# A change to a kernel

A Trainium2 kernel in Tile. Each change is traced through the code before it is run; then its result is given, and at the end why.

## The inputs

From the reference program:

~~~python
D_MODEL = 1024
BATCH = 1
SEQ = 1024
DEPTH = 2
CHUNK = 64
Q_BLOCK = 128
HEAD_DIM = 64
NEG_INF = -1e30
LN_EPS = 1e-5
RMS_EPS = 1e-6
MLA_HEADS = 8
MLA_Q_RANK = 384
MLA_KV_RANK = 256
MLA_NOPE = 64
MLA_ROPE = 32
MLA_V = 64
ROPE_THETA = 10000.0
SWA_HEADS = 8
SWA_KV_HEADS = 2
SWA_WINDOW = 128
SWA_LEFT_CHUNKS = SWA_WINDOW // CHUNK
FOX_HEADS = 8
CK_HEADS = 8
CK_LEFT_CHUNKS = 8
REL_MAX = 256
REL_TABLE = REL_MAX + CHUNK
D_FF = -(-8 * D_MODEL // (3 * 256)) * 256
DEEPNORM_ALPHA = (2 * DEPTH) ** 0.25
DEEPNORM_BETA = (8 * DEPTH) ** -0.25
AB_SPLITS = (MLA_Q_RANK, MLA_KV_RANK, MLA_ROPE, SWA_HEADS * HEAD_DIM, SWA_KV_HEADS * HEAD_DIM, SWA_KV_HEADS * HEAD_DIM)
CD_SPLITS = (FOX_HEADS * HEAD_DIM,) * 3 + (FOX_HEADS,) + (CK_HEADS * HEAD_DIM,) * 3
AB_MIX = MLA_HEADS * MLA_V + SWA_HEADS * HEAD_DIM
CD_MIX = (FOX_HEADS + CK_HEADS) * HEAD_DIM
kernel_name = 'hybrid_chunk_causal_mla_swa_fox_relpos_deepnorm'
_drawn_inputs = setup_inputs
def setup_inputs(seed: int = 0) -> dict:
    key = jax.random.key(seed)
    ks = jax.random.split(key, 20)
    ne, no = (DEPTH + 1) // 2, DEPTH // 2
    f32 = jnp.float32
    def normal(k, shape, scale):
        return jax.random.normal(k, shape, f32) * scale
    def gain(k, shape):
        return 1.0 + normal(k, shape, 0.02)
    return {
        'x': normal(ks[0], (BATCH, SEQ, D_MODEL), 1.0),
        'ab_w_in': normal(ks[1], (ne, D_MODEL, sum(AB_SPLITS)), D_MODEL ** -0.5),
        'ab_q_norm': gain(ks[2], (ne, MLA_Q_RANK)),
        'ab_w_uq': normal(ks[3], (ne, MLA_Q_RANK, MLA_HEADS * (MLA_NOPE + MLA_ROPE)), MLA_Q_RANK ** -0.5),
        'ab_kv_norm': gain(ks[4], (ne, MLA_KV_RANK)),
        'ab_w_ukv': normal(ks[5], (ne, MLA_KV_RANK, MLA_HEADS * (MLA_NOPE + MLA_V)), MLA_KV_RANK ** -0.5),
        'ab_sinks': normal(ks[6], (ne, SWA_HEADS), 0.5),
        'ab_w_out': normal(ks[7], (ne, AB_MIX, D_MODEL), DEEPNORM_BETA * AB_MIX ** -0.5),
        'cd_w_in': normal(ks[8], (no, D_MODEL, sum(CD_SPLITS)), D_MODEL ** -0.5),
        'cd_b_forget': jax.random.uniform(ks[9], (no, FOX_HEADS), dtype=f32, minval=1.0, maxval=5.0),
        'cd_rel_bias': normal(ks[10], (no, REL_TABLE, CK_HEADS), 0.2),
        'cd_w_out': normal(ks[11], (no, CD_MIX, D_MODEL), DEEPNORM_BETA * CD_MIX ** -0.5),
        'ln1_g': gain(ks[12], (DEPTH, D_MODEL)),
        'ln1_b': normal(ks[13], (DEPTH, D_MODEL), 0.02),
        'ffn_w_gate': normal(ks[14], (DEPTH, D_MODEL, D_FF), D_MODEL ** -0.5),
        'ffn_w_up': normal(ks[15], (DEPTH, D_MODEL, D_FF), D_MODEL ** -0.5),
        'ffn_w_down': normal(ks[16], (DEPTH, D_FF, D_MODEL), DEEPNORM_BETA * D_FF ** -0.5),
        'ln2_g': gain(ks[17], (DEPTH, D_MODEL)),
        'ln2_b': normal(ks[18], (DEPTH, D_MODEL), 0.02),
    }
def setup_inputs(seed=0):
    import zlib
    import numpy as np
    out = dict(_drawn_inputs(seed))
    spreads = {}
    factors = {'ab_q_norm': 8.0, 'ab_kv_norm': 8.0, 'ab_sinks': 74.785, 'cd_rel_bias': 8.0}
    for name, (base, spread) in spreads.items():
        noise = np.random.default_rng([zlib.crc32(name.encode()), seed]).standard_normal(out[name].shape)
        drawn = base * np.exp(spread * noise) if base else spread * noise
        out[name] = jnp.asarray(drawn.astype(out[name].dtype))
    for name, factor in factors.items():
        out[name] = (out[name] * factor).astype(out[name].dtype)
    return out
~~~

## The kernel

This version passes the check below. Parts that the changes do not touch are left out, as marked.

~~~python
import math
from contextlib import ExitStack
import numpy as np
import concourse.bass as bass
import concourse.tile as tile
from concourse import mybir
from concourse.masks import make_identity
from concourse._compat import with_exitstack
F32 = mybir.dt.float32
F32R = mybir.dt.float32r
AF = mybir.ActivationFunctionType
ALU = mybir.AluOpType
PSUM = bass.MemoryType.PSUM
DRAM = bass.MemoryType.DRAM
S = 1024
D = 1024
P = 128
KT = D // P
TT = S // P
HD = 64
FF = 2816
NF = FF // P
ALPHA = 4.0 ** 0.25
LN_EPS = 1e-5
RMS_EPS = 1e-6
NEG = -1e30
WC = 512
CFG = dict(gp=30, wrp=3, whp=6, sp=3, hp=6, bp=2, tp=11, pd=3, ps=2, pt=2, pv=1)
def fv(ap):
    return ap.bitcast(F32)
class Core:
    def __init__(self, ctx, tc):
        self.nc = nc = tc.nc
        self.tc = tc
        pool = lambda name, bufs, **kw: ctx.enter_context(tc.tile_pool(name=name, bufs=bufs, **kw))
        self.cp = pool("cp", 1)
        self.gp = pool("gp", CFG["gp"])
        self.wrp = pool("wrp", CFG["wrp"])
        self.whp = pool("whp", CFG["whp"])
        self.sp = pool("sp", CFG["sp"])
        self.hp = pool("hp", CFG["hp"])
        self.bp = pool("bp", CFG["bp"])
        self.tp = pool("tp", CFG["tp"])
        self.mp = pool("mp", 4)
        self.stp = pool("stp", 2)
        self.dp = pool("dp", 1, space=DRAM)
        self.pd = pool("pd", CFG["pd"], space=PSUM)
        self.ps = pool("ps", CFG["ps"], space=PSUM)
        self.pt = pool("pt", CFG["pt"], space=PSUM)
        self.pv = pool("pv", CFG["pv"], space=PSUM)
        self.n = 0
        self.wpool = True
        self.bank = 0
        self.ident = self.cp.tile([P, P], F32, name="ident")
        make_identity(nc, self.ident)
        self.mhalf = self.cp.tile([P, 1], F32, name="mhalf")
        nc.gpsimd.memset(self.mhalf, -0.5)
    def nm(self, s):
        self.n += 1
        return f"{s}_{self.n}"
    def g(self, dt=F32R):
        return self.gp.tile([P, 1024], dt, tag="g", name=self.nm("g"))
    def h(self, dt=F32R):
        return self.hp.tile([P, 1024], dt, tag="h", name=self.nm("h"))
    def w(self):
        return self.whp.tile([P, 2, WC], F32R, tag="wh", name=self.nm("wh"))
    def wflat(self):
        return self.w().rearrange("p l c -> p (l c)")
    def s(self):
        return self.sp.tile([P, 1024], F32, tag="s", name=self.nm("s"))
    def t(self):
        return self.tp.tile([P, 512], F32, tag="t", name=self.nm("t"))
    def b(self):
        return self.bp.tile([P, 1024], F32, tag="b", name=self.nm("b"))
    def m(self, w=1, tag="m"):
        return self.mp.tile([P, 8], F32, tag=tag, name=self.nm("m"))[:, 0:w]
    def psd(self):
        return self.pd.tile([P, 512], F32, tag="d", name=self.nm("pd"))
    def pss(self):
        return self.ps.tile([P, 512], F32, tag="s", name=self.nm("ps"))
    def pst(self):
        return self.pt.tile([P, 512], F32, tag="t", name=self.nm("pt"))
    def psv(self):
        return self.pv.tile([P, 512], F32, tag="v", name=self.nm("pv"))
    def split(self, hi, lo, src):
        self.nc.scalar.copy(hi, src)
        self.nc.vector.tensor_tensor(lo, src, fv(hi), op=ALU.subtract)
    def weight(self, src, cols, hl=None):
        raw = self.wrp.tile([P, WC], F32, tag="wr", name=self.nm("wr"))[:, 0:cols]
        if hl is None:
            hl = self.w()
        hl = hl[:, :, 0:cols]
        self.nc.sync.dma_start(raw, src)
        if self.wpool:
            self.nc.scalar.copy(hl[:, 0, :], raw)
            self.nc.gpsimd.tensor_tensor(hl[:, 1, :], raw, fv(hl[:, 0, :]), op=ALU.subtract)
        else:
            self.split(hl[:, 0, :], hl[:, 1, :], raw)
        return hl
    def ftile(self, src, tile=lambda: None):
        return [self.weight(src[i], 512, tile()) for i in range(2)]
    def mm3(self, out, stat, mov, first, last, more=False):
        for i, (a, c) in enumerate(((0, 0), (0, 1), (1, 0))):
            self.nc.tensor.matmul(out, stat[a], mov[c], start=first and i == 0, stop=last and i == 2, skip_group_check=more)
    def fproj(self, ws, xt, half):
        out = self.psd()
        for k in range(KT):
            hl = ws[k // 4]
            c = (k % 4) * P
            self.mm3(out, (hl[:, 0, c : c + P], hl[:, 1, c : c + P]), self.feat(xt, k, half), k == 0, k == KT - 1)
        return out
    def load_row_bcast(self, ap):
        t = self.b()
        self.nc.sync.dma_start(t, ap.partition_broadcast(P))
        return t
    def rstd(self, var, eps):
        r = self.m()
        self.nc.gpsimd.tensor_scalar(r, var, 1.0, eps, op0=ALU.mult, op1=ALU.add)
        r2 = self.m(1, "r2")
        self.nc.gpsimd.tensor_tensor(r2, r, self.mhalf, op=ALU.pow)
        return r2
    def ln_stats(self, y):
        nc = self.nc
        st = self.stp.tile([P, 2, 6], F32, tag="st", name=self.nm("st"))
        for i in range(2):
            nc.vector.bn_stats(st[:, i, :], y[:, i * 512 : i * 512 + 512])
        mv = self.m(2, "mv")
        nc.vector.bn_aggr(mv, st)
        return mv, self.rstd(mv[:, 1:2], LN_EPS)
    def ln_turn(self, y, xt, tt):
        nc = self.nc
        for q in range(2):
            p = self.pst()
            for k in range(4):
                c = (q * 4 + k) * P
                nc.tensor.transpose(p[:, k * P : k * P + P], y[:, c : c + P], self.ident)
            o = slice(tt % 4 * P, tt % 4 * P + P)
            for k in range(2):
                hi, lo = (x[q * 2 + k][tt // 4][:, :, o] for x in xt)
                self.split(hi, lo, p[:, k * 256 : k * 256 + 256].rearrange("p (k c) -> p k c", k=2))
    def ln_pipe(self, y, g, b, turn, done, short=(), sums=None):
        st = {}
        nc = self.nc
        def stats(i):
            if sums is None:
                mv, r = self.ln_stats(y[i])
                return mv[:, 0:1], -1.0, r
            ns = self.m(1, "ns")
            nc.vector.tensor_scalar(ns, sums[i][:, 0:1], sums[i][:, 1:2], -1.0 / D, op0=ALU.add, op1=ALU.mult)
            sq = self.m(1, "sq")
            nc.scalar.activation(self.h(F32), y[i], AF.Square, bias=ns, accum_out=sq)
            r = self.m()
            nc.gpsimd.tensor_scalar(r, sq, 1.0 / D, LN_EPS, op0=ALU.mult, op1=ALU.add)
            r2 = self.m(1, "r2")
            nc.gpsimd.tensor_tensor(r2, r, self.mhalf, op=ALU.pow)
            return ns, 1.0, r2
        def push(i):
            if 0 <= i - 1 < TT and i - 1 not in short:
                yt = y[i - 1]
                mean, sign, r = st[i - 1]
                nm = self.m(1, "nm")
                nc.vector.scalar_tensor_tensor(nm, mean, sign, r, op0=ALU.mult, op1=ALU.mult)
                nc.scalar.activation(yt, yt, AF.Identity, bias=nm, scale=r)
                nc.vector.tensor_tensor(yt, yt, g, op=ALU.mult)
            if i < TT:
                st[i] = stats(i)
            if i in short:
                yt = y[i]
                mean, sign, r = st[i]
                for op, s, row in ((ALU.subtract if sign < 0 else ALU.add, mean, g), (ALU.mult, r, b)):
                    for o in (slice(0, 512), slice(512, D)):
                        nc.vector.scalar_tensor_tensor(yt[:, o], yt[:, o], s, row[:, o], op0=op,
                                                       op1=ALU.mult if row is g else ALU.add)
                        if row is b:
                            done(i, yt[:, o], o)
            z = i - 2
            if 0 <= z < TT and z not in short:
                nc.vector.tensor_tensor(y[z], y[z], b, op=ALU.add)
                done(z, y[z])
                if turn is not None:
                    turn(z)
            if turn is not None and i - 1 in short:
                turn(i - 1)
        return push
    def new_xt(self):
        return [[[self.g().rearrange("p (k c) -> p k c", k=2) for _ in range(2)] for _ in range(KT // 2)] for _ in range(2)]
    @staticmethod
    def feat(xt, k, half):
        return tuple(x[k // 2][half][:, k % 2, :] for x in xt)
    @staticmethod
    def feat_tt(xt, k, tt):
        o = slice(tt % 4 * P, tt % 4 * P + P)
        return tuple(x[k // 2][tt // 4][:, k % 2, o] for x in xt)
    def blocks(self):
        return {}
    def block(self, xb, name):
        if name not in xb:
            homes = {"b22": (self.h, self.h), "t4": (self.h, self.g)}.get(name, (self.g, self.g))
            xb[name] = [[x().rearrange("p (k c) -> p k c", k=2) for _ in range(2)] for x in homes]
        return xb[name]
    def turn_block(self, xb, name, src, tt):
        self.bank = (self.bank + 1) % 4
        p = (self.pst, self.psv, self.pst, self.psd)[self.bank]()
        for k in range(4):
            self.nc.tensor.transpose(p[:, k * P : k * P + P], src[:, k * P : k * P + P], self.ident)
        o = slice(tt % 4 * P, tt % 4 * P + P)
        hi, lo = self.block(xb, name)
        for k in range(2):
            self.split(hi[k][:, :, o], lo[k][:, :, o], p[:, k * 256 : k * 256 + 256].rearrange("p (k c) -> p k c", k=2))
    def turn_blocks(self, y, xb):
        def turn(tt):
            for i in range(2):
                self.turn_block(xb, f"b{i + 1}{1 + tt // 4}", y[tt][:, i * 512 : i * 512 + 512], tt)
        return turn
    def turn_sums(self, xr_scr, xb, tt):
        nc = self.nc
        a, b = slice(0, 512), slice(512, D)
        x, z = (self.s() if tt % 2 == 0 else self.b() for _ in range(2))
        for r, i in ((x, tt - 4), (z, tt)):
            nc.sync.dma_start(r, xr_scr[i * P : i * P + P, :])
        t1, t2, t3 = (self.t() for _ in range(3))
        for name, o, p, q in (("t1", t1, z[:, a], x[:, a]), ("t2", t2, z[:, b], t1),
                              ("t3", t3, z[:, b], z[:, a]), ("t4", t2, x[:, b], t2)):
            nc.vector.tensor_tensor(o, p, q, op=ALU.subtract)
            self.turn_block(xb, name, o, tt)
    def ffn(self, xb, y, xr_scr, wgu, wd, lng, lnb, turn_next, done, scr):
        half = NF // 2
        lo, hi = slice(0, 512), slice(512, 1024)
        ops = [{} for _ in range(half)]
        for j in range(half):
            for n in ("a11", "a12", "a22", "s1", "s2", "s3", "s4", "t1", "t2", "t3", "t4"):
                ops[j][n] = scr(n, [P, 512])
            b = lambda i, o: wd[(j + i * half) * P : (j + i * half + 1) * P, o]
            ops[j].update(b11=b(0, lo), b12=b(0, hi), b21=b(1, lo), b22=b(1, hi))
        self.gate_up(xb, xr_scr, wgu, ops)
        return self.down(y, xr_scr, ops, lng, lnb, turn_next, done)
    def hilo(self, src, hl):
        self.split(hl[:, 0], hl[:, 1], src)
        return hl
    def gate_up(self, xb, xr_scr, wgu, ops):
        nc = self.nc
        half = NF // 2
        order = [j + i * half for j in range(half) for i in range(2)]
        big = lambda: self.g().rearrange("p (l c) -> p l c", l=2)
        add = lambda o, x, z: nc.vector.tensor_tensor(o, x, z, op=ALU.add)
        sub = lambda o, x, z: nc.vector.tensor_tensor(o, x, z, op=ALU.subtract)
        def load(f, i, j):
            raw = self.wrp.tile([P, WC], F32, tag="wr", name=self.nm("wr"))
            nc.sync.dma_start(raw, wgu[2 * f + i, j])
            return raw
        def prep(f, w):
            a11, a21, a22 = load(f, 0, 0), load(f, 1, 0), load(f, 1, 1)
            st = self.s()
            sa, sb = st[:, 0:512], st[:, 512:1024]
            w["a11"] = self.hilo(a11, self.w())
            add(sa, a21, a22)
            w["s1"] = self.hilo(sa, big())
            sub(sa, sa, a11)
            w["s2"] = self.hilo(sa, big())
            sub(sb, a11, a21)
            a12 = load(f, 0, 1)
            w["a12"] = self.hilo(a12, self.w())
            w["s3"] = self.hilo(sb, big())
            w["a22"] = self.hilo(a22, self.w())
            sub(sa, a12, sa)
            w["s4"] = self.hilo(sa, big())
            return w
        def down_sums(j):
            o = ops[j]
            r1, r2 = self.g(F32), self.g(F32)
            b11, b12, b21, b22 = (r[:, c] for r in (r1, r2) for c in (slice(0, 512), slice(512, 1024)))
            for t, n in ((b11, "b11"), (b12, "b12"), (b21, "b21"), (b22, "b22")):
                nc.sync.dma_start(t, o[n])
            sub(b11, b12, b11)
            sub(b12, b22, b12)
            sub(b22, b22, b11)
            sub(b21, b21, b22)
            for t, n in ((b11, "t1"), (b12, "t3"), (b22, "t2"), (b21, "t4")):
                nc.gpsimd.dma_start(o[n], t)
        kept = {}
        def hidden(f, h0, h1):
            o = ops[f % half]
            put = lambda n, t: nc.gpsimd.dma_start(o[n], t)
            if f < half:
                kept[f] = h0, h1
                put("a11", h0)
                s3 = self.t()
                sub(s3, h0, h1)
                put("s3", s3)
                return
            a11, a21 = kept.pop(f - half)
            put("a12", h0)
            put("a22", h1)
            add(a21, a21, h1)
            put("s1", a21)
            sub(a11, a21, a11)
            put("s2", a11)
            s4 = self.t()
            sub(s4, h0, a11)
            put("s4", s4)
        def product(p, w, name, first=True):
            hi, lo = self.block(xb, name)
            for k in range(4):
                c = slice(k * P, k * P + P)
                self.mm3(p, (w[:, 0, c], w[:, 1, c]), (hi[k // 2][:, k % 2], lo[k // 2][:, k % 2]), first and k == 0, k == 3, not first)
        def head(w):
            p1 = self.psd()
            product(p1, w["a11"], "b11")
            u = self.t()
            nc.scalar.copy(u, p1)
            return p1, u
        def gate0(w, p1):
            product(p1, w["a12"], "b21", first=False)
            g = self.t()
            nc.scalar.activation(g, p1, AF.Silu)
            return g
        def m6(w, u):
            p = self.pss()
            product(p, w["s2"], "t2")
            nc.vector.tensor_tensor(u, p, u, op=ALU.add)
        def tail(f, w, u, g):
            p = self.pst()
            product(p, w["s3"], "t3")
            u3 = self.t()
            nc.vector.tensor_tensor(u3, p, u, op=ALU.add)
            p5 = self.psd()
            product(p5, w["s1"], "t1")
            c22 = self.t()
            nc.vector.tensor_tensor(c22, p5, u3, op=ALU.add)
            p = self.pss()
            product(p, w["a22"], "t4")
            nc.vector.tensor_tensor(u3, p, u3, op=ALU.add)
            nc.vector.tensor_tensor(u3, u3, g, op=ALU.mult)
            product(p5, w["s4"], "b22", first=False)
            nc.vector.tensor_tensor(u, p5, u, op=ALU.add)
            nc.scalar.activation(u, u, AF.Silu)
            nc.vector.tensor_tensor(c22, c22, u, op=ALU.mult)
            hidden(f, u3, c22)
        def plain(p, w, i, half):
            b = [f"b{k}{1 + half}" for k in (1, 2)]
            product(p, w[f"a{i}1"], b[0])
            product(p, w[f"a{i}2"], b[1], first=False)
        def plain_half(w, half):
            p = self.psd()
            plain(p, w, 1, half)
            g = self.t()
            nc.scalar.activation(g, p, AF.Silu)
            p = self.pss()
            plain(p, w, 2, half)
            nc.vector.tensor_tensor(g, p, g, op=ALU.mult)
            return g
        pw = [{f"a{i + 1}{j + 1}": self.hilo(load(f, i, j), tile()) for i in range(2) for j in range(2)}
              for f, tile in zip(order, (self.w, big))]
        h0 = [plain_half(w, 0) for w in pw]
        h1 = plain_half(pw[0], 1)
        self.turn_sums(xr_scr, xb, 4)
        hidden(order[0], h0[0], h1)
        self.turn_sums(xr_scr, xb, 5)
        h1 = plain_half(pw[1], 1)
        nxt = prep(order[2], {})
        self.turn_sums(xr_scr, xb, 6)
        hidden(order[1], h0[1], h1)
        self.turn_sums(xr_scr, xb, 7)
        down_sums(0)
        for i, f in enumerate(order):
            if i < 2:
                continue
            w = nxt
            if i + 1 < NF:
                nxt = prep(order[i + 1], {})
            p1, u = head(w)
            m6(w, u)
            g = gate0(w, p1)
            if i % 2 == 1:
                down_sums(i // 2)
            tail(f, w, u, g)
    def down(self, y, xr_scr, ops, lng, lnb, turn_next, done):
        nc = self.nc
        n = NF // 2
        lo, hi = slice(0, 512), slice(512, 1024)
        add = lambda o, x, z: nc.vector.tensor_tensor(o, x, z, op=ALU.add)
        def parts(j, a, b, homes=None):
            raw = self.g(F32)
            nc.sync.dma_start(raw[:, lo], ops[j][a])
            nc.sync.dma_start(raw[:, hi], ops[j][b])
            h, l = (next(homes) if homes else self.wflat() for _ in range(2))
            self.split(h, l, raw)
            return h, l
        def mms(p, op, mt, first, last, more=False):
            h, l = op
            c = slice(mt * P, mt * P + P)
            self.mm3(p, (h[:, c], l[:, c]), (h[:, hi], l[:, hi]), first, last, more)
        def product(p, a, b, first=True, m=n):
            for j in range(m):
                op = parts(j, a, b)
                for mt in range(4):
                    mms(p[mt], op, mt, first and j == 0, j == n - 1, not first)
        bank_a = lambda: [self.psd(), self.psd(), self.psd(), self.psv()]
        bank_b = lambda: [self.pss(), self.pss(), self.pst(), self.pst()]
        pa, pb = bank_a(), bank_b()
        product(pa, "a11", "b11")
        us = [self.s() for _ in range(2)]
        u = [us[mt // 2][:, mt % 2 * 512 : mt % 2 * 512 + 512] for mt in range(4)]
        for mt in range(4):
            nc.scalar.copy(u[mt], pa[mt])
        product(pb, "s1", "t1")
        for tt in range(TT):
            y[tt] = self.g(F32)
            nc.sync.dma_start(y[tt], xr_scr[tt * P : tt * P + P, :])
            nc.scalar.mul(y[tt], y[tt], ALPHA)
        for mt in range(4):
            add(y[4 + mt][:, hi], pb[mt], y[4 + mt][:, hi])
        product(pa, "a12", "b21", first=False)
        for mt in range(4):
            add(y[mt][:, lo], pa[mt], y[mt][:, lo])
        product(pb, "s4", "b22", first=False)
        for mt in range(4):
            add(y[mt][:, hi], pb[mt], y[mt][:, hi])
        push = self.ln_pipe(y, self.load_row_bcast(lng), self.load_row_bcast(lnb), turn_next, done, (TT - 2, TT - 1))
        pa = bank_a()
        product(pa, "s2", "t2")
        for mt in range(4):
            add(u[mt], pa[mt], u[mt])
            add(y[mt][:, hi], u[mt], y[mt][:, hi])
        pb = bank_b()
        kept = 4
        homes = iter([self.h() for _ in range(6)] + [self.s().bitcast(F32R), self.g()])
        product(pb, "s3", "t3")
        last = [parts(j, "a22", "t4", homes) for j in range(n - kept, n)]
        for mt in range(4):
            push(mt)
        for mt in range(4):
            add(u[mt], pb[mt], u[mt])
            add(y[4 + mt][:, hi], u[mt], y[4 + mt][:, hi])
            add(y[4 + mt][:, lo], u[mt], y[4 + mt][:, lo])
        pa = bank_a()
        product(pa, "a22", "t4", m=n - kept)
        for mt in range(4):
            for j in range(kept):
                mms(pa[mt], last[j], mt, False, j == kept - 1)
            add(y[4 + mt][:, lo], pa[mt], y[4 + mt][:, lo])
            push(4 + mt)
        return push
class Row:
    def __init__(self, weight, pre, a, n, t, v, m):
        self.weight, self.pre, self.stages = weight, pre, (a, n, t, v, m)
def nop():
    pass
def chain(jobs):
    ready = jobs[0][0]()
    for i, (_, body) in enumerate(jobs):
        now, ready = ready, jobs[i + 1][0]() if i + 1 < len(jobs) else None
        yield from body(now)
def drain(gen):
    for _ in gen:
        pass
class Mixers(Core):
    def stream(self, groups):
        live = []
        def step(new, pump):
            if new is not None:
                live.insert(0, [new, 0])
                new.stages[0]()
            for age in (1, 2, 3, 4):
                if age == 2:
                    pump(0.5)
                for r in live:
                    if r[1] == age:
                        r[0].stages[age]()
            pump(1.0)
            for r in live:
                r[1] += 1
            while live and live[-1][1] > 4:
                live.pop()
        for make, fill, cost in groups:
            rows = make()
            total = sum(r.weight for r in rows)
            spent, due = [0.0], [0.0]
            def pump_to(x):
                while spent[0] < x:
                    c = next(fill, None)
                    if c is None:
                        spent[0] = float("inf")
                    else:
                        spent[0] += c
            for i, r in enumerate(rows):
                if i == 0:
                    r.pre()
                if i + 2 < len(rows):
                    rows[i + 2].pre()
                base, part = due[0], cost * r.weight / total
                step(r, lambda f: pump_to(base + part * f))
                due[0] = base + part
            if make is not groups[-1][0]:
                drain(fill)
        for _ in range(5):
            step(None, lambda f: None)
        drain(fill)
    def fproj_steps(self, ws, xt, half, nk, evac):
        out = self.psd()
        o = slice(half * 512, half * 512 + 512)
        for k in range(nk):
            hl = ws[k // 4]
            c = (k % 4) * P
            self.mm3(out, (hl[:, 0, c : c + P], hl[:, 1, c : c + P]), self.feat(xt, k, half), k == 0, k == nk - 1)
            if k % 2 == 1:
                yield 1.3
        evac(out, o)
        yield 0.0
    def tok_steps(self, xt, tt, ws, n, evac):
        p = self.psd()[:, 0:n]
        nk = len(ws)
        for k in range(nk):
            self.mm3(p, self.feat_tt(xt, k, tt), ws[k], k == 0, k == nk - 1)
            if k % 2 == 1:
                yield 6 * n / 2400.0
        evac(p, tt)
        yield 0.0
    def out_weights(self, wo, kts, j0, j1, tile):
        ws = []
        for j in range(j0, j1):
            n, k = j // 4, kts[j % 4]
            ws.append(self.weight(wo[k * P : k * P + P, n * 512 : n * 512 + 512], 512, tile().rearrange("p (l c) -> p l c", l=2)))
        return ws
    def out_proj(self, o_scr, x_src, ws, kts, y, push=None, more=None, sums=None):
        nc = self.nc
        load = lambda tt: self.weight(o_scr[tt, :, kts[0] : kts[-1] + 1, :].rearrange("p k c -> p (k c)"), 512)
        nxt = load(0)
        if more is not None:
            ws = ws + more()
        for tt in range(TT):
            oh, nxt = nxt, load(tt + 1) if tt + 1 < TT else None
            if x_src is not None:
                nc.sync.dma_start(y[tt], x_src[tt * P : tt * P + P, :])
            for n in range(2):
                o = slice(n * 512, n * 512 + 512)
                p = self.psd()
                for i in range(4):
                    c = slice(i * P, i * P + P)
                    w = ws[n * 4 + i]
                    self.mm3(p, (oh[:, 0, c], oh[:, 1, c]), (w[:, 0], w[:, 1]), i == 0, i == 3)
                    if i % 2 == 1:
                        yield 1.3
                if x_src is not None:
                    nc.vector.scalar_tensor_tensor(y[tt][:, o], y[tt][:, o], ALPHA, p, op0=ALU.mult, op1=ALU.add)
                else:
                    if n == 0:
                        sums[tt] = self.m(2, "sm")
                    nc.vector.tensor_tensor_reduce(out=y[tt][:, o], in0=p, in1=y[tt][:, o], scale=1.0, scalar=0.0,
                                                   op0=ALU.add, op1=ALU.add, accum_out=sums[tt][:, n : n + 1])
            if push is not None:
                push(tt)
    def attention_rows(self, pre, qk, bias, vt, scale, lo_kb, store):
        nc = self.nc
        rows = []
        for j in range(TT // 2):
            pair = {}
            for qi in range(2):
                rows.append(self.attention_row(pre if j + qi == 0 else nop, qk, bias, vt, scale, lo_kb, store, j, qi, pair))
        return rows
    def attention_row(self, pre, qk, bias, vt, scale, lo_kb, store, j, qi, pair):
        nc = self.nc
        i = 2 * j + qi
        first, last = lo_kb(2 * j), 2 * j + 1
        k0 = lo_kb(i)
        nkb = i - k0 + 1
        w = nkb * P
        st = {}
        def a():
            sb = st["s"] = self.s()
            cuts = [0, w] if w <= 512 else [0, ((nkb + 1) // 2) * P, w]
            m = -3.0e38
            for x, y in zip(cuts[:-1], cuts[1:]):
                p = self.pss()[:, 0 : y - x]
                qk(p, i, k0 * P + x, y - x)
                m0, m = m, self.m(1, "mx")
                in1 = bias(i, k0 * P + x, y - x, w - x)
                nc.vector.tensor_tensor_reduce(out=sb[:, x:y], in0=p, in1=in1, scale=1.0, scalar=m0,
                                               op0=ALU.add, op1=ALU.max, accum_out=m)
            neg = self.m(1, "neg")
            nc.vector.tensor_scalar(neg, m, -scale, 1.0, op0=ALU.mult, op1=ALU.mult)
            sm = st["sm"] = self.m(1, "sm")
            nc.scalar.activation(sb[:, 0:w], sb[:, 0:w], AF.Exp, bias=neg, scale=scale, accum_out=sm)
        def n():
            sb, rc = st["s"], self.m(1, "rc")
            nc.vector.reciprocal(rc, st["sm"])
            nc.gpsimd.tensor_scalar(sb[:, 0:w], sb[:, 0:w], rc, 1.0, op0=ALU.mult, op1=ALU.mult)
        def t():
            sb = st["s"]
            for g in range(first // 4, last // 4 + 1):
                if g not in pair:
                    pair[g] = [self.h().rearrange("p (k q) -> p k q", q=256) for _ in range(2)]
                b0, b1 = max(4 * g, k0), min(4 * g + 4, i + 1)
                z0, z1 = max(4 * g, first), min(4 * g + 4, last + 1)
                q = slice(qi * P, qi * P + P)
                for zz in ((z0, min(b0, z1)), (max(b1, z0), z1)):
                    if zz[1] > zz[0]:
                        for x in pair[g]:
                            nc.gpsimd.memset(fv(x[:, zz[0] - 4 * g : zz[1] - 4 * g, q]), 0.0)
                if b1 <= b0:
                    continue
                tp = self.pst()
                for kb in range(b0, b1):
                    nc.tensor.transpose(tp[:, (kb - b0) * P : (kb - b0) * P + P],
                                        sb[:, (kb - k0) * P : (kb - k0) * P + P], self.ident)
                src = tp[:, 0 : (b1 - b0) * P].rearrange("p (k q) -> p k q", q=P)
                dst = slice(b0 - 4 * g, b1 - 4 * g)
                self.split(pair[g][0][:, dst, q], pair[g][1][:, dst, q], src)
        def v():
            pv = st["pv"] = self.psv()[:, 0:256]
            c = 0
            for kb in range(first, last + 1):
                for l in range(2):
                    nc.tensor.matmul(pv, vt(kb), pair[kb // 4][l][:, kb % 4, :], start=c == 0,
                                     stop=c == 2 * (last + 1 - first) - 1)
                    c += 1
        def m():
            self.merge(st["pv"], 256, lambda o: store(j * 256, o), scale != 1.0)
        return Row(1.0 + nkb, pre, a, n, t, v if qi else nop, m if qi else nop)
    def merge(self, pv, w, store, spare=False):
        t = self.t()
        self.nc.scalar.copy(t[0:HD, 0:w], pv[HD:P])
        o = self.t()
        if spare:
            self.nc.scalar.copy(o[0:HD, 0:w], pv[0:HD])
            self.nc.gpsimd.tensor_tensor(o[0:HD, 0:w], o[0:HD, 0:w], t[0:HD, 0:w], op=ALU.add)
        else:
            self.nc.vector.tensor_tensor(o[0:HD, 0:w], pv[0:HD], t[0:HD, 0:w], op=ALU.add)
        store(o[0:HD, 0:w])
    def o_dst(self, o_scr, kt, row, q0, nq):
        a = o_scr[q0 // P : q0 // P + nq // P, row : row + HD, kt, :]
        return a.rearrange("t p c -> p t c")
    def qk64(self, qt, ql, kt):
        nc = self.nc
        def f(p, i, c, w):
            q = slice(i * P, i * P + P)
            nc.tensor.matmul(p, qt[:, q], kt[:, c : c + w], start=True, stop=False)
            nc.tensor.matmul(p, ql[:, q], kt[:, c : c + w], start=False, stop=True)
        return f
    def pair_jobs(self, xt, wqk, i0, out, open_ln=None):
        nc = self.nc
        tiles = {}
        def q_evac(p, o):
            if "q" not in tiles:
                tiles["q"] = out["q"] = [self.g() for _ in range(4)]
                for ql, r in zip(tiles["q"][2:], (0, HD)):
                    nc.gpsimd.memset(fv(ql[HD - r : P - r, :]), 0.0)
            for t, ql, r in zip(tiles["q"][:2], tiles["q"][2:], (0, HD)):
                nc.scalar.mul(t[r : r + HD, o], p[r : r + HD], 0.125)
                nc.sync.dma_start(fv(t[HD - r : P - r, o]), fv(t[r : r + HD, o]))
                nc.vector.scalar_tensor_tensor(ql[r : r + HD, o], p[r : r + HD], 0.125, fv(t[r : r + HD, o]),
                                               op0=ALU.mult, op1=ALU.subtract)
        def k_evac(p, o):
            if "k" not in tiles:
                tiles["k"] = out["k"] = [self.g() for _ in range(2)]
            for t, r in zip(tiles["k"], (0, HD)):
                nc.scalar.copy(t[r : r + HD, o], p[r : r + HD])
                nc.vector.tensor_tensor(t[HD - r : P - r, o], p[r : r + HD], fv(t[r : r + HD, o]), op=ALU.subtract)
        def body(evac):
            def f(ws):
                for half in range(2):
                    yield from self.fproj_steps(ws, xt, half, KT, evac)
            return f
        if open_ln is not None:
            def both(ws):
                for half in range(2):
                    yield from self.fproj_steps(ws[0], xt, half, KT, q_evac)
                    yield from self.fproj_steps(ws[1], xt, half, KT, k_evac)
                    if half == 0:
                        open_ln(TT)
                        open_ln(TT + 1)
            return [(lambda: (self.ftile(wqk[i0]), self.ftile(wqk[i0 + 1])), both)]
        return [(lambda: self.ftile(wqk[i0]), body(q_evac)), (lambda: self.ftile(wqk[i0 + 1]), body(k_evac))]
    def v_jobs(self, xt, load, out):
        def evac(p, tt):
            if tt % 4 == 0:
                for q in range(2):
                    out.setdefault(q, []).append(self.g().rearrange("p (t h d) -> p t h d", t=4, h=2))
            for q in range(2):
                t = out[q][tt // 4][:, tt % 4]
                self.split(t[:, :, 0:HD], t[:, :, HD:P], p[:, q * P : q * P + P].rearrange("p (h d) -> p h d", d=HD))
        def body(ws):
            for tt in range(TT):
                yield from self.tok_steps(xt, tt, ws, 256, evac)
        return [(load, body)]
    def v_weights(self, src, nchunk):
        ws = [self.weight(src[i], 512) for i in range(nchunk)]
        return [(w[:, 0, c : c + 256], w[:, 1, c : c + 256]) for w in ws for c in (0, 256)]
    def mixer_cd(self, xt, wqk, wv, wf, bf, relb, o_scr, c_scr, out_early, open_ln):
# ... lines 690 to 692 left out
        def proj(n):
            jobs = []
            if n % 2 == 0:
                g = n // 2
                jobs += self.v_jobs(xt, lambda: self.v_weights(wv[g * 4 : g * 4 + 4], 4), vs[g])
            return self.pair_jobs(xt, wqk, 2 * n, qk[n], open_ln if n == 0 else None) + jobs
        def gate(w):
            st["cq"] = self.forget_gate(xt, w, bf, c_scr)
            yield 0.0
        first = proj(0)
        drain(chain(first[:1] + [(lambda: self.weight(wf, 64), gate)] + first[1:]))
        def make(n):
            def rows():
                typ, pair = n // 4, n % 4
                r = []
                for hh in range(2):
                    head = pair * 2 + hh
                    bt = {}
                    if typ == 0:
                        def pre(bt=bt, head=head):
                            bt[0] = self.b()
                            nc.sync.dma_start(bt[0], c_scr[head : head + 1, :].partition_broadcast(P))
                        bias = self.fox_bias(bt, st["cq"], head)
                        lo = lambda i: 0
                    else:
                        def pre(bt=bt, head=head):
                            bt[0] = self.b()
                            nc.sync.dma_start(bt[0][:, 0:640], relb[head])
                            nc.gpsimd.memset(bt[0][0:HD, 576:640], NEG)
                            nc.gpsimd.memset(bt[0][HD:P, 0:HD], NEG)
# ... lines 723 to 730 left out
            return rows
        cost = lambda n: 34.0 if n == 7 else 20.8 + (20.8 if n % 2 == 1 else 0.0)
        self.stream([(make(n), chain(proj(n + 1)) if n < 7 else out_early(), cost(n)) for n in range(8)])
    def fox_bias(self, bt, cq, head):
        nc = self.nc
        def f(i, c, w, rest):
            t = self.t()[:, 0:w]
            if c + w < (i + 1) * P:
                nc.scalar.activation(t, bt[0][:, c : c + w], AF.Identity, bias=cq[:, i, head : head + 1], scale=-1.0)
            else:
                nc.gpsimd.tensor_scalar(t, bt[0][:, c : c + w], -1.0, cq[:, i, head : head + 1], op0=ALU.mult, op1=ALU.add)
                nc.gpsimd.affine_select(out=t[:, w - P : w], in_=t[:, w - P : w], pattern=[[-1, P]],
                                        compare_op=ALU.is_ge, fill=NEG, base=0, channel_multiplier=1)
            return t
        return f
    def forget_gate(self, xt, w, bf, c_scr):
        nc = self.nc
        z = self.cp.tile([P, 8, 8], F32, name="fz")
        bfb = self.cp.tile([P, 8], F32, name="bfb")
# ... lines 750 to 756 left out
        t = self.pst()
        for tt in range(TT):
            nc.tensor.transpose(t[:, tt * 8 : tt * 8 + 8], fT[0:8, tt * P : tt * P + P], self.ident[0:8, 0:8])
        nc.vector.tensor_tensor(z, t[:, 0:64].rearrange("p (t h) -> p t h", h=8),
# ... lines 761 to 789 left out
        cq = self.cp.tile([P, 8, 8], F32, name="cq")
        t = self.pst()
        for tt in range(TT):
            nc.tensor.transpose(t[:, tt * 8 : tt * 8 + 8], cT[0:8, tt * P : tt * P + P], self.ident[0:8, 0:8])
        nc.vector.tensor_copy(cq, t[:, 0:64].rearrange("p (t h) -> p t h", h=8))
        return cq
    def swa_kv(self, xt, wqs, sinks, w):
        nc = self.nc
        sk = self.cp.tile([P, 8], F32, name="sk")
        nc.sync.dma_start(sk, sinks.partition_broadcast(P))
        nsk = self.cp.tile([P, 8], F32, name="nsk")
# ... lines 801 to 830 left out
        def evac(pr):
            def f(p, o):
                if len(out) < 2 * pr + 2:
                    out.extend(self.g() for _ in range(2))
                for z in range(2):
                    t = out[pr * 2 + z]
                    pz = p[z * HD : z * HD + HD]
                    nc.scalar.mul(t[hr, o], pz, 0.125)
                    nc.vector.scalar_tensor_tensor(t[lr, o], pz, 0.125, fv(t[hr, o]), op0=ALU.mult, op1=ALU.subtract)
            return f
        def body(pr):
            def f(ws):
                for half in range(2):
                    yield from self.fproj_steps(ws, xt, half, KT, evac(pr))
            return f
        return [(lambda pr=pr: self.ftile(wqs[2 + g * 2 + pr]), body(pr)) for pr in range(2)]
    def swa_rows(self, g, qs, swab, o_scr):
        bt = {}
        def pre():
            bt[0] = self.b().rearrange("p (h k) -> p h k", k=256)
            self.nc.sync.dma_start(bt[0], swab[g])
        return [self.swa_row(g, i, qs, bt, pre if i == 0 else nop, o_scr) for i in range(TT)]
    def swa_row(self, g, i, qs, bt, pre, o_scr):
        nc = self.nc
# ... lines 855 to 861 left out
        def a():
            sb = st["s"] = self.s().rearrange("p (h k) -> p h k", k=256)
            mx = self.m(4, "mx")
            for hp in range(2):
                p = self.pss().rearrange("p (h k) -> p h k", k=256)
                for z in range(2):
                    h = hp * 2 + z
                    nc.tensor.matmul(p[:, z, 0:kw], qs[h][:, q], kk[g][:, ks], start=True, stop=False)
                    nc.tensor.matmul(p[:, z, 0:kw], qs[h][:, q], kl[g][:, ks], start=False, stop=True)
                for z in range(2):
                    h = hp * 2 + z
# ... lines 873 to 882 left out
        def n():
            sb, es, sm, rc = st["s"], st["es"], st["sm"], self.m(4, "rc")
            nc.vector.tensor_tensor(sm, sm, es, op=ALU.add)
            nc.vector.reciprocal(rc, sm)
            for h in range(4):
                nc.gpsimd.tensor_scalar(sb[:, h, 0:kw], sb[:, h, 0:kw], rc[:, h : h + 1], 1.0, op0=ALU.mult, op1=ALU.mult)
        def t():
            sb = st["s"]
            pt = st["pt"] = [self.h().rearrange("p (k c) -> p k c", c=512) for _ in range(2)]
            for kb in range(nkb):
                tp = self.pst()
                for h in range(4):
                    nc.tensor.transpose(tp[:, h * P : h * P + P], sb[:, h, kb * P : kb * P + P], self.ident)
                self.split(pt[0][:, kb, :], pt[1][:, kb, :], tp)
        def v():
            pv = st["pv"] = self.psv()
            for kb in range(nkb):
                for l in range(2):
                    nc.tensor.matmul(pv, vs[g][:, k0 + kb, :], st["pt"][l][:, kb, :],
                                     start=kb + l == 0, stop=kb == nkb - 1 and l == 1)
        def m():
            def store(o):
                ov = o.rearrange("d (a b q) -> d b a q", a=2, b=2)
                for par in range(2):
                    nc.sync.dma_start(o_scr[i, par * HD : par * HD + HD, 4 + g * 2 : 6 + g * 2, :], ov[:, par])
            self.merge(st["pv"], 512, store)
        return Row(1.0, pre, a, n, t, v, m)
    def latent_jobs(self, xt, wcq, wkv, rope_t, cq_scr, kv_scr, kr_scr):
        nc = self.nc
        tab = self.cp.tile([P, 2, 8, 16], F32, name="ropet")
        nc.sync.dma_start(tab, rope_t)
        def weights(src, cols):
            hl = [self.weight(src[k], cols, None if k < 4 else self.g().rearrange("p (l c) -> p l c", l=2)) for k in range(KT)]
            return [(w[:, 0], w[:, 1]) for w in hl]
        def kv_evac(p, tt):
# ... lines 918 to 927 left out
            self.rms_store(p[:, 0:256], 256, kv_scr[tt])
            pend.append((kp, tt))
            if len(pend) > 1:
                kr_out()
        def kr_out():
            kp, tt = pend.pop(0)
            t = self.pst()[:, 0:P]
            nc.tensor.transpose(t, kp[:, 0:P], self.ident)
            kt = self.t().bitcast(F32R).rearrange("p (l c) -> p l c", l=2)[:, :, 0:P]
            self.split(kt[:, 0], kt[:, 1], t)
            for l in range(2):
                nc.sync.dma_start(kr_scr[l, :, tt * P : tt * P + P], fv(kt[:, l]))
        pend = []
        def cq_body(ws):
            for tt in range(TT):
                yield from self.tok_steps(xt, tt, ws, 384, lambda p, tt: self.rms_store(p, 384, cq_scr[tt]))
        def kv_body(ws):
            for tt in range(TT):
                yield from self.tok_steps(xt, tt, ws, 288, kv_evac)
            kr_out()
        return [(lambda: weights(wcq, 384), cq_body), (lambda: weights(wkv, 288), kv_body)]
    def rms_store(self, p, n, dst):
        nc = self.nc
        c = self.t()[:, 0:n]
        ss = self.m(1, "ss")
        nc.scalar.activation(c, p, AF.Square, accum_out=ss)
        r = self.m()
        nc.gpsimd.tensor_scalar(r, ss, 1.0 / n, RMS_EPS, op0=ALU.mult, op1=ALU.add)
        r2 = self.m(1, "r2")
        nc.gpsimd.tensor_tensor(r2, r, self.mhalf, op=ALU.pow)
        nc.vector.tensor_scalar(c, p, r2, 1.0, op0=ALU.mult, op1=ALU.mult)
        nc.sync.dma_start(dst, c)
    def mla(self, cq_scr, kv_scr, kr_scr, qr_scr, gains, wuq, wuk, wuv, rope_f, o_scr):
        nc = self.nc
        gn = self.cp.tile([P, 5], F32, name="gains")
# ... lines 963 to 966 left out
        def prep():
# ... lines 968 to 971 left out
            ckt = st["ck"] = [[pairs()] for _ in range(2)]
            for tt in range(TT):
                c = self.g(F32)
                nc.sync.dma_start(c[:, 0:384], cq_scr[tt])
# ... lines 976 to 991 left out
            for half in range(2):
                pp = []
                for i in range(2):
                    yield from self.fproj_steps(w[i], cqt, half, 3, lambda p, o: pp.append(p))
                o = slice(half * 512, half * 512 + 512)
                for r, (a, b, op) in enumerate(((cs, sn, ALU.subtract), (sn, cs, ALU.add))):
# ... lines 998 to 1006 left out
        def pair_jobs(n):
            def body(key, nk, rope):
                def f(w):
                    ct = st["c" + key]
                    dst = qk[n][key] = [[self.g() for _ in range(2)] for _ in range(2)]
                    rope(dst)
                    def evac(p, o):
                        for z in range(2):
                            r = slice(z * HD, z * HD + HD)
                            self.split(dst[z][0][r, o], dst[z][1][r, o], p[r])
                    for half in range(2):
                        yield from self.fproj_steps([w], ct, half, nk, evac)
                return f
            def q_rope(d):
                for l in range(2):
                    for r in range(2):
                        src = qr_scr[l, r, n * 32 : n * 32 + 32, :]
                        nc.sync.dma_start(fv(d[0][l][HD + r * 32 : HD + r * 32 + 32, :]), src)
                        nc.sync.dma_start(fv(d[1][l][r * 32 : r * 32 + 32, :]), src)
            def k_rope(d):
                for l in range(2):
                    nc.sync.dma_start(fv(d[0][l][HD:P, :]), kr_scr[l, HD:P, :])
                    nc.sync.dma_start(fv(d[1][l][0:HD, :]), kr_scr[l, 0:HD, :])
            jobs = [(lambda: self.weight(wuq[n], 384), body("q", 3, q_rope)), (lambda: self.weight(wuk[n], 256), body("k", 2, k_rope))]
            if n % 2 == 0:
                g = n // 2
                def v_body(ws):
                    return self.v_jobs(st["ck"], None, vs[g])[0][1](ws)
                jobs.append((lambda: self.v_weights(wuv[g : g + 1], 1), v_body))
            return jobs
        def make(n):
            def rows():
                r = []
                if not zb:
                    zb.append(self.b())
                    nc.gpsimd.memset(zb[0][:, 0:640], 0.0)
                    nc.gpsimd.memset(zb[0][0:HD, 576:640], NEG)
                for hh in range(2):
                    def f(p, i, c, w, q=qk[n]["q"][hh], k=qk[n]["k"][hh]):
                        self.mm3(p, (q[0][:, i * P : i * P + P], q[1][:, i * P : i * P + P]),
                                 (k[0][:, c : c + w], k[1][:, c : c + w]), True, True)
                    bias = lambda i, c, w, rest: zb[0][:, 640 - w : 640] if rest == w else zb[0][:, 0:w]
                    vt = lambda kb, v=vs[n // 2][n % 2], hh=hh: v[kb // 4][:, kb % 4, hh, :]
                    dst = lambda q0, o, hh=hh: nc.sync.dma_start(self.o_dst(o_scr, n, hh * HD, q0, 256),
# ... lines 1051 to 1055 left out
    def mixer_ab(self, xt, w0, a, scr, o_scr, out_early):
        cq_scr, kv_scr = scr("cq_scr", [TT, P, 384]), scr("kv_scr", [TT, P, 256])
        kr_scr, qr_scr = scr("kr_scr", [2, P, S]), scr("qr_scr", [2, 2, P, S])
        self.swa_kv(xt, a["ab_f"], a["sinks"], w0)
# ... lines 1060 to 1062 left out
        def fill0():
            yield from chain(self.latent_jobs(xt, a["ab_cq"], a["ab_kv"], a["rope_t"], cq_scr, kv_scr, kr_scr)
                             + self.swa_q_jobs(1, xt, a["ab_f"], q1))
        def fill1():
            yield from prep()
            yield from chain(pair_jobs(0))
        groups = [(lambda: self.swa_rows(0, q0, a["swab"], o_scr), fill0(), 76.0),
                  (lambda: self.swa_rows(1, q1, a["swab"], o_scr), fill1(), 38.0)]
        for n in range(4):
            groups.append((make(n), chain(pair_jobs(n + 1)) if n < 3 else out_early(), (13.0, 18.2, 13.0, 34.0)[n]))
        self.stream(groups)
@with_exitstack
def tile_hybrid_trunk(ctx, tc, x, xT, ab_f, ab_cq, ab_kv, uq, uk, uv, gains, sinks, ab_wo, cd_f, cd_v, cd_wf, bf, relb, cd_wo,
# ... lines 1076 to 1078 left out
    scr = lambda name, shape: c.dp.tile(shape, F32, name=c.nm(name))
# ... lines 1080 to 1091 left out
    for layer in range(layers):
        o_scr = scr(f"o_scr{layer}", [TT, P, KT, P])
        y = [None] * TT
        wo = cd_wo if layer else ab_wo
        early, late = ([0, 1, 2, 3], [4, 5, 6, 7]) if layer else ([4, 5, 6, 7], [0, 1, 2, 3])
        late_ws = []
        def out_early(y=y, o_scr=o_scr, x_src=x_src, wo=wo, early=early, late=late, late_ws=late_ws):
            y[:] = [c.g(F32) for _ in range(TT)]
            yield from c.out_proj(o_scr, x_src, c.out_weights(wo, early, 0, 8, c.g), early, y)
            late_ws.extend(c.out_weights(wo, late, 0, 5, c.g))
        if layer == 0:
            c.mixer_ab(xt, w0, a, scr, o_scr, out_early)
        else:
            c.mixer_cd(xt, cd_f, cd_v, cd_wf, bf, relb, o_scr, scr("c_scr", [8, S]), out_early, open_ln)
        xr_scr = scr(f"xr_scr{layer}", [S, D])
        xb = c.blocks()
        lng, lnb = c.load_row_bcast(ln1g[layer]), c.load_row_bcast(ln1b[layer])
        sums = {}
        push = c.ln_pipe(y, lng, lnb, c.turn_blocks(y, xb), lambda tt, yt, o=slice(0, D), xr_scr=xr_scr: nc.gpsimd.dma_start(xr_scr[tt * P : tt * P + P, o], yt), (3, TT - 1), sums)
        drain(c.out_proj(o_scr, None, late_ws, late, y, push, lambda: c.out_weights(wo, late, 5, 8, lambda: c.s().bitcast(F32R)), sums))
        push(TT)
        push(TT + 1)
        y2 = [None] * TT
        if layer == layers - 1:
            done = lambda tt, yt, o=slice(0, D): nc.sync.dma_start(out[tt * P : tt * P + P, o], yt)
            xt = turn = x_src = None
        else:
            x_src = scr("x_scr", [S, D])
            done = lambda tt, yt, o=slice(0, D), x_scr=x_src: nc.gpsimd.dma_start(x_scr[tt * P : tt * P + P, o], yt)
            made = []
            def turn(tt, made=made, y2=y2):
                if not made:
                    made.append(c.new_xt())
                c.ln_turn(y2[tt], made[0], tt)
        open_ln = c.ffn(xb, y2, xr_scr, wgu[layer], wd[layer], ln2g[layer], ln2b[layer], turn, done, scr)
        if turn is not None:
            xt = made[0]
    open_ln(TT)
    open_ln(TT + 1)
def _ftiles(w):
    k, f = w.shape
    n = max(1, k // 512)
    return w.reshape(n, k // P // n, P, f // P, P).transpose(3, 0, 2, 1, 4).reshape(f // P, n, P, k // n)
def _rows(w, per):
    k, f = w.shape
    return w.reshape(k // P // per, per, P, f).transpose(0, 2, 1, 3).reshape(k // P // per, P, per * f)
def _layout(i):
# ... lines 1139 to 1185 left out
    r["rope_f"] = np.stack([np.tile(t.T, (8, 1)) for t in (cos, sin)])
    return r
_ARGS = ["x", "xT", "ab_f", "ab_cq", "ab_kv", "uq", "uk", "uv", "gains", "sinks", "ab_wo", "cd_f", "cd_v", "cd_wf", "bf", "relb",
         "cd_wo", "ln1g", "ln1b", "wgu", "wd", "ln2g", "ln2b", "swab", "rope_t", "rope_f"]
def kernel(**inputs):
# ... lines 1191 to 1195 left out
    for name in _ARGS:
        v = np.ascontiguousarray(lay[name])
        arrays[f"in_{name}"] = v
        args.append(nc.dram_tensor(f"in_{name}", v.shape, mybir.dt.from_np(v.dtype), kind="ExternalInput").ap())
    args.append(nc.dram_tensor("out_x", (S, D), F32, kind="ExternalOutput").ap())
    with tile.TileContext(nc, schedule_with_timeline_sim=True) as tc:
        tile_hybrid_trunk(tc, *args)
    r = _run(nc, [arrays], core_ids=[0])
    return r.results[0]["out_x"].reshape(1, S, D)
~~~

## The check

Each version is built for the chip and then run in the instruction-level simulator with its race detector on. The run must end, and the outputs must be finite and agree with the reference within bounds. A version can fail by a data race, a semaphore race, a deadlock, NaN or inf, wrong values, a read of memory that it has not written, or a refusal by the build. The simulator fills memory that was never written with NaN and refuses most reads of bytes that still belong to an earlier tile. Tile gives a tile its slot at its first write; tiles of one tag take their slots in the order in which the code first writes them, while other ready work may be reordered; a deadlock over slots is found when the kernel is built.

## Change 1, to the kernel above

~~~diff
--- before.py
+++ after.py
@@ -390,8 +390,9 @@
             h, l = op
             c = slice(mt * P, mt * P + P)
             self.mm3(p, (h[:, c], l[:, c]), (h[:, hi], l[:, hi]), first, last, more)
-        def product(p, a, b, first=True, m=n):
+        def product(p, a, b, first=True, m=n, between=lambda j: None):
             for j in range(m):
+                between(j)
                 op = parts(j, a, b)
                 for mt in range(4):
                     mms(p[mt], op, mt, first and j == 0, j == n - 1, not first)
@@ -416,7 +417,9 @@
         product(pb, "s4", "b22", first=False)
         for mt in range(4):
             add(y[mt][:, hi], pb[mt], y[mt][:, hi])
-        push = self.ln_pipe(y, self.load_row_bcast(lng), self.load_row_bcast(lnb), turn_next, done, (TT - 2, TT - 1))
+        turns = []
+        put_off = None if turn_next is None else lambda tt: turns.append(tt) if tt < 3 else turn_next(tt)
+        push = self.ln_pipe(y, self.load_row_bcast(lng), self.load_row_bcast(lnb), put_off, done, (2, 3, 6, 7))
         pa = bank_a()
         product(pa, "s2", "t2")
         for mt in range(4):
@@ -434,7 +437,7 @@
             add(y[4 + mt][:, hi], u[mt], y[4 + mt][:, hi])
             add(y[4 + mt][:, lo], u[mt], y[4 + mt][:, lo])
         pa = bank_a()
-        product(pa, "a22", "t4", m=n - kept)
+        product(pa, "a22", "t4", m=n - kept, between=lambda j: turn_next(turns.pop(0)) if turns and j % 2 == 1 else None)
         for mt in range(4):
             for j in range(kept):
                 mms(pa[mt], last[j], mt, False, j == kept - 1)
~~~

### Trace

1. Hunks in order.
 - Hunk 1: `product` gains `between=lambda j: None`, called before `parts(j, a, b)`. It touches no buffer by itself.
 - Hunk 2: a `turns` list and a `put_off` wrapper that records turns 0, 1, 2 and forwards the rest. `short` in `ln_pipe` grows from (6, 7) to (2, 3, 6, 7), so rows 2 and 3 use the half-row vector form.
 - Hunk 3: the a22/t4 product replays recorded turns at odd j. This touches the pst banks, the g slots of `new_xt`, and PE order between matmuls of open groups in `pa`.

2. Hunk 1, other callers: the six other products pass no `between`, so the default returns None. In the changed call m = 11 - 4 = 7, so j is 0..6 and the odd values are 1, 3, 5. That gives three pops for at most three recorded turns.

3. Hunk 2, `push` by hand with TT = 8.
 - push(0): stats 0. push(1): normalise 0, stats 1.
 - push(2): normalise 1, stats 2, short row 2 written and stored; z = 0 gets b, `done`, `turn(0)`, giving [0].
 - push(3): i-1 = 2 is short, so no normalise; stats 3, short row 3; z = 1 gets b, `done`, `turn(1)`; then `i - 1 in short` gives `turn(2)`, so [0, 1, 2].
 - push(4): stats 4; z = 2 is skipped; `turn(3)` goes straight through.
 - push(5): normalise 4, stats 5; z = 3 skipped.
 - push(6): normalise 5, stats 6, short 6, z = 4 finished and turned.
 - push(7): stats 7, short 7, z = 5 turned, then turn(6). push(8): turn(7). push(9): nothing.
 Each row is normalised once, stored once and turned once.

4. Is the short form the same value for rows 2 and 3? `sums` is None here, so sign = -1.0 and mean = `mv[:, 0:1]`. The first pass is (y - mean)·g, the second (that·r) + b, equal to the long form up to rounding. Both halves take `o`, and both `done` lambdas accept `o`. Operands are fp32 SBUF tiles on the vector engine with [P, 1] scalars, as rows 6 and 7 use.

5. Are rows 2 and 3 complete at their push? Low halves got `pa` after a12/b21; high halves got s1-free `add(y[mt][:, hi], pb[mt], ...)` and then `u[mt]` after s2/t2. Correction: for rows 0..3 the s4/b22 add on `pb` follows the s1 part, which itself went into rows 4..7 and stays accumulated in `pb`. All these writes precede `push(mt)`, so completion is unchanged.

6. Does any write hit y[0..2] between recording and replay? After push(3) the code writes only `y[4 + mt]` and `u[mt]`. push(4) normalises nothing of rows 0..2. The `done` DMAs only read y. The replayed transposes therefore read final rows, through `y2[tt]`, the same list filled in `down`.

7. Hunk 3, replay order: turn 0 before j = 1, turn 1 before j = 3, turn 2 before j = 5, then turn 3 in push(4) after the mt = 0 tail. `made` is filled at turn 0 and `xt = made[0]` is read after `ffn` returns. Half 0 gets columns 0..511 from turns 0..3, half 1 from turns 4..7, so no xt column stays unwritten.

8. Do transposes break the open accumulation? `pa` holds pd ×3 and pv ×1; `ln_turn` takes `self.pst()` from pt. Per the Trainium skill's PSUM page, a start clears bits only in the bank it targets, so the open groups keep theirs. The start stays at j = 0 and the stop at the kept j = 3.

9. Can pt slots lock? `pb[2]` and `pb[3]` occupy both pt slots until `add(u[mt], pb[mt], ...)`. Turns 0..2 now follow those adds in code. Each pst tile of turns 0..3 frees after its two `split` pairs, which need no result of the open `pa` groups. Turn 3 depends on row 3 alone. No cycle appears.

10. The g slots, 30: y takes 8, xt half 0 takes 8 at turn 0, one home takes 1, so 17 plus raws during the product. Half 1 starts at turn 4 (push 6), reaching 25 plus nothing new from `parts`. Raws of `parts` free after their split into whp, whose readers are the matmuls just ahead. Keeping y[0..2] longer does not raise this.

11. Small tags: short rows release mv, r2 at once and take no "nm" tile; st and mp pressure falls. The g and b rows stay live until push(9), as both b slots did before.

12. Last layer: `turn_next` None gives `put_off` None; `turns` is empty, so the conditional never calls `turn_next`. The `else lambda` parses with its own inner conditional as intended.

13. Omitted parts of `tile_hybrid_trunk` do not bear on these lines. The riskiest access is the deferred transpose of y[0..2] among open `pa` groups; `p = self.pst()` and the absence of later writes to these rows close it. The forecast is that the version passes.

Verdict before the run: it passes the check (chance of passing: 93 in 100).

### Result

The version passed the check. It also gave the right result on a Trainium2 chip.

## Why change 1 passed

A near version read memory that it had not written, or went out of bounds:

~~~text
RuntimeError: Attempt to read data for sbuf tensor g_2463_11463 (id: 1762) accessed memory that's potentially conflicting with
  - g_2415_11233 (line 62, id: 1718)
~~~

From that version to this one:

~~~diff
--- before.py
+++ after.py
@@ -419,5 +419,5 @@
             add(y[mt][:, hi], pb[mt], y[mt][:, hi])
         turns = []
-        put_off = None if turn_next is None else lambda tt: turns.append(lambda: turn_next(tt))
+        put_off = None if turn_next is None else lambda tt: turns.append(tt) if tt < 3 else turn_next(tt)
         push = self.ln_pipe(y, self.load_row_bcast(lng), self.load_row_bcast(lnb), put_off, done, (2, 3, 6, 7))
         pa = bank_a()
@@ -438,5 +438,5 @@
             add(y[4 + mt][:, lo], u[mt], y[4 + mt][:, lo])
         pa = bank_a()
-        product(pa, "a22", "t4", m=n - kept, between=lambda j: turns.pop(0)() if turns and j % 2 == 1 else None)
+        product(pa, "a22", "t4", m=n - kept, between=lambda j: turn_next(turns.pop(0)) if turns and j % 2 == 1 else None)
         for mt in range(4):
             for j in range(kept):
@@ -444,6 +444,4 @@
             add(y[4 + mt][:, lo], pa[mt], y[4 + mt][:, lo])
             push(4 + mt)
-            while turns:
-                turns.pop(0)()
         return push
 class Row:
~~~

The easiest place to break is the last turn. `down` returns `push`, and row 7's turn comes only from push(8), through `if turn is not None and i - 1 in short: turn(i - 1)`. For layer 0 that call is `open_ln(TT)` in `both`, after `down` has returned and half 0 is projected. Nothing there empties `turns`.

The passing version records only `if tt < 3`. Turns 0, 1 and 2 are in the list after push(3), and `between` pops them at j = 1, 3 and 5 of seven trips. Turns 3 to 7 go straight to `turn_next`, so turn 7 fills the last 128 columns of the half 1 tiles before half 1 is read.

The near version appended every turn. Its `while turns:` emptied the list only inside `down`, so the entry added by push(8) was never called. Columns 384 to 511 of the half 1 tiles then stayed unwritten. The message fits: a read of `g_2463_11463` met bytes still belonging to `g_2415_11233`. That this is such an xt tile is likely; the message gives no column.

The deciding rule, that a deferred call must have a later drain, comes from the code. The refusal of bytes of an earlier tile comes from the check and the message. The transposes between matmuls are safe for `has_written`: on the PSUM skill page a start clears bits only in its own bank, and `pst` is not among the `pa` banks.

The trace in hindsight. Step 3 decided it by following the turns to "push(8): turn(7)", and step 7 used it for column coverage. Neither placed push(8) in `open_ln`, after `down` had returned and before the half 1 projection. Step 13 ranked the deferred transposes riskiest, while the near version broke at the final turn.

Step 5, "s1-free": `pb` holds s1 plus s4 when added to rows 0 to 3; the step corrects this itself.
Step 11, "st and mp pressure falls": each row still takes one `st` tile in `ln_stats`; only the "nm" tiles fall.
Step 11, "live until push(9)": g and b are last read in push(7), because push(8) and push(9) skip rows 6 and 7.

The result settles slot supply in steps 9 and 10, and the deferred transposes. No step leaned on left-out lines.

To carry over. When a change puts calls into a list to run later, find every place that can still append, including a closure called after the function returns, and check that something drains the list before the data is read.
